# A change to a kernel

A Trainium2 kernel in Tile. Each change is traced through the code before it is run; then its result is given, and at the end why.

## The inputs

From the reference program:

~~~python
D_MODEL = 1024
BATCH = 1
SEQ = 256
DEPTH = 1
GRID_W = 64
CTX_LEN = 256
EPS = 1e-6
DN_HEADS = 4
DN_DK = 128
DN_DV = 128
DN_KEY = DN_HEADS * DN_DK
DN_VAL = DN_HEADS * DN_DV
DN_CONV = 3
CHUNK = 64
SC_WIDTH = 512
SC_CONV = 3
FN_GROUPS = 4
FN_GROUP_DIM = 128
FN_WIDTH = FN_GROUPS * FN_GROUP_DIM
N_BRANCH = 3
D_FF = ((8 * D_MODEL // 3 + 255) // 256) * 256
IN_SIZES = (2 * DN_KEY + DN_VAL, DN_VAL, 4 * DN_HEADS, 3 * SC_WIDTH, FN_WIDTH)
N_IN = 2 * DN_KEY + DN_VAL + DN_VAL + 4 * DN_HEADS + 3 * SC_WIDTH + FN_WIDTH
DEPTH_2 = 2
HEAD_DIM = 64
ROPE_BASE = 10000.0
CHUNK_2 = 128
D_RET = D_MODEL // 2
D_MLSTM = D_MODEL // 2
H_RET = D_RET // HEAD_DIM
H_MLSTM = D_MLSTM // HEAD_DIM
CONV_W = 3
AB_IN = 4 * D_RET + 4 * D_MLSTM + 4 * H_MLSTM
AB_SPLITS = tuple(int(s) for s in np.cumsum([D_RET] * 4 + [D_MLSTM] * 4))
H_ATTN = D_MODEL // HEAD_DIM
H_KV = 4
GQA_G = H_ATTN // H_KV
WINDOW = 128
BLK = 128
ATTN_IN = D_MODEL + 2 * H_KV * HEAD_DIM
def setup_inputs(seed=0):
    out = dict(first_inputs(seed))
    for name, value in second_inputs(seed + 1).items():
        if name != "x":
            out[name + "_2"] = value
    return out
def setup_inputs(seed=0):
    import zlib
    import numpy as np
    out = dict(_drawn_inputs(seed))
    spreads = {}
    factors = {'ctx': 12.032,
     'c_ctx': 20.693,
     'norm1_g': 6.198,
     'dn_a_log': 2.978,
     'dn_onorm_g': 35.307,
     'b_gate': 8.0,
     'norm2_g': 8.0,
     'final_g': 2.683,
     'norm_w_2': 5.555,
     'ret_norm_w_2': 8.0,
     'mlstm_conv_b_2': 64.0,
     'mlstm_norm_w_2': 46.26,
     'attn_q_norm_w_2': 21.458,
     'attn_k_norm_w_2': 8.0,
     'attn_sink_2': 8.0}
    for name, (base, spread) in spreads.items():
        noise = np.random.default_rng([zlib.crc32(name.encode()), seed]).standard_normal(out[name].shape)
        drawn = base * np.exp(spread * noise) if base else spread * noise
        out[name] = jnp.asarray(drawn.astype(out[name].dtype))
    for name, factor in factors.items():
        out[name] = (out[name] * factor).astype(out[name].dtype)
    return out
~~~

## The kernel

This version passes the check below. Parts that the changes do not touch are left out, as marked.

~~~python
import heapq
import math
from contextlib import ExitStack
import numpy as np
import concourse.bass as bass
import concourse.tile as tile
from concourse import mybir
F32 = mybir.dt.float32
F32R = mybir.dt.float32r
I32 = mybir.dt.int32
BF16 = mybir.dt.bfloat16
AF = mybir.ActivationFunctionType
ALU = mybir.AluOpType
AX = mybir.AxisListType
PSUM = bass.MemoryType.PSUM
P = 128
T = 256
KD = 8
NFF = 22
FFG = ((0, 8), (8, 8), (16, 6))
PE_MODS = ()
SUMMED = 3
EPS = 1e-6
MAGIC = float(0x5F3759DF)
ROWS = (("c", 1024), ("c_ctx", 1024), ("c_2", 1024), ("c_ctx_2", 1024),
        ("dt_bias", 8), ("a_log", 8), ("lg", 16), ("sink", 16))
COLS = (("b_mod", 48), ("norm1", 8), ("conv", 36), ("onorm", 1), ("scconv", 12), ("b_gate", 24),
        ("norm2", 8), ("final", 8), ("ada_b", 96), ("norm_w", 32), ("retw", 4), ("mconv", 24),
        ("mconvb", 8), ("gate_b", 1), ("mlw", 4), ("qnw", 1), ("knw", 1), ("qnw_s", 1), ("knw_s", 1), ("cvec", 16), ("cvec_2", 16))
def _offsets(spec):
    out, o = {}, 0
    for n, w in spec:
        out[n] = (o, w)
        o += w
    return out, o
ROW_OFF, NROW = _offsets(ROWS)
COL_OFF, NCOL = _offsets(COLS)
def _log1p_coefficients(deg):
    k = np.arange(200)
    e = 0.5 * (1 + np.cos(np.pi * (k + 0.5) / 200))
    f = np.log1p(e) / e
    c = np.polynomial.chebyshev.Chebyshev.fit(2 * e - 1, f, deg, domain=[-1, 1])
    p = c.convert(kind=np.polynomial.Polynomial)
    q = np.polynomial.Polynomial([0.0])
    base = np.polynomial.Polynomial([-1.0, 2.0])
    for i, a in enumerate(p.coef):
        q = q + a * base ** i
    return [float(v) for v in q.coef]
L1P = _log1p_coefficients(10)
def constants():
    f = np.float32
    t = np.arange(P)
    le = (t[:, None] <= t[None, :])
    ge = (t[:, None] >= t[None, :])
    gt = (t[:, None] > t[None, :])
    lt = (t[:, None] < t[None, :])
    ident = np.eye(P)
    ones = np.ones((P, P))
    diff = t[None, :] - t[:, None]
    df = np.stack([np.maximum(diff, 0)] + [128 * n + diff for n in (1, 2, 3)], 1)
    db = np.stack([np.maximum(-diff, 0)] + [128 * n - diff for n in (1, 2, 3)], 1)
    half = np.zeros((P, 2))
    half[:64, 0] = 1
    half[64:, 1] = 1
    pos = np.arange(T)
    inv = (10000.0 ** (-np.arange(16, dtype=f) / 16)).astype(f)
    ang = np.concatenate([(pos // 64).astype(f)[None, :] * inv[:, None],
                          (pos % 64).astype(f)[None, :] * inv[:, None]], 0)
    cos, sin = np.cos(ang), np.sin(ang)
    cosf = np.concatenate([cos, cos, cos, cos], 0)
    sinf = np.concatenate([-sin, sin, -sin, sin], 0)
    s = 1.0 / math.sqrt(T * P)
    al = 2 * np.pi * np.outer(pos, pos) / T
    dft = np.stack([np.concatenate([np.cos(al[i * P:(i + 1) * P]), np.sin(al[i * P:(i + 1) * P])], 1)
                    for i in range(2)], 1)
    ac = 2 * np.pi * np.outer(t, t) / P
    cc = np.stack([np.cos(ac) * s, -np.sin(ac) * s], 1)
    win = np.stack([np.where(t[None, :] > t[:, None], -1e30, 0.0),
                    np.where(t[:, None] > t[None, :], -1e30, 0.0)], 1)
    lsel = np.zeros((P, P))
    pmask = np.zeros((P, 4))
    for d in range(2):
        for h in range(8):
            lsel[32 * d + h, 64 * (h % 2):64 * (h % 2) + 64] = 1
            pmask[32 * d + h, h // 2] = 1
    blocks = [("ident", ident), ("ones", ones), ("le", le), ("ge", ge), ("gt", gt), ("lt", lt),
              ("df", df), ("db", db), ("half", half), ("cos", cosf), ("sin", sinf), ("dft", dft),
              ("cc", cc), ("win", win), ("lsel", lsel), ("pmask", pmask)]
    groups = (("ident", "ones", "le", "ge", "gt", "lt", "half", "lsel", "pmask"), ("dft",), ("cc",),
              ("df", "db"), ("cos", "sin"), ("win",))
    table = {n: np.asarray(a, dtype=f).reshape(P, -1) for n, a in blocks}
    off, o, arrs = {}, 0, []
    for g in groups:
        start = o
        for n in g:
            off[n] = (o, table[n].shape[1], start)
            o += table[n].shape[1]
            arrs.append(table[n])
        off[g] = (start, o - start, start)
    return off, np.ascontiguousarray(np.concatenate(arrs, 1))
CONST_OFF, CONST = constants()
BASE = ("ident", "ones", "le", "ge", "gt", "lt", "half", "lsel", "pmask")
TICK, RINGS = 10240 / 3, ("g", "s")
class VTile:
    def __init__(self, tag, shape, dt):
        self.tag, self.shape, self.dt = tag, list(shape), dt
        self.cells = int(np.prod(shape[1:])) if tag != "dram" else int(np.prod(shape))
        self.log, self.ops, self.real, self.end, self.slot, self.prev = [], [], None, 0.0, None, None
def _groups(side):
    out, cur = [], None
    for tok in side.replace("(", " ( ").replace(")", " ) ").split():
        if tok == "(":
            cur = []
        elif tok == ")":
            out.append(cur)
            cur = None
        elif cur is None:
            out.append([tok])
        else:
            cur.append(tok)
    return out
class View:
    def __init__(self, vt, a, chain, dt):
        self.vt, self.a, self.chain, self.dt = vt, a, chain, dt
        self.shape = a.shape
    def _to(self, a, op, dt=None):
        assert a.base is not None
        return View(self.vt, a, self.chain + (op,), dt or self.dt)
    def __getitem__(self, k):
        return self._to(self.a[k], lambda r: r[k])
    def rearrange(self, pattern, **d):
        lhs, rhs = (_groups(s) for s in pattern.split("->"))
        shape, names = [], []
        for g, n in zip(lhs, self.a.shape):
            known = int(np.prod([d[x] for x in g if x in d] or [1]))
            for x in g:
                shape.append(d[x] if x in d or len(g) > 1 and x in d else n // known)
                names.append(x)
        a = self._view(self.a, shape)
        order = [names.index(x) for g in rhs for x in g]
        a = a.transpose(order)
        it, out = iter(a.shape), []
        for g in rhs:
            out.append(int(np.prod([next(it) for _ in g])))
        return self._to(self._view(a, out), lambda r: r.rearrange(pattern, **d))
    @staticmethod
    def _view(a, shape):
        b = a.view()
        b.shape = tuple(shape)
        return b
    def unsqueeze(self, i):
        return self._to(np.expand_dims(self.a, i), lambda r: r.unsqueeze(i))
    def to_broadcast(self, shape):
        return self._to(np.broadcast_to(self.a, shape), lambda r: r.to_broadcast(shape))
    def bitcast(self, dt):
        return self._to(self.a.view(), lambda r: r.bitcast(dt), dt)
    def real(self):
        r = self.vt.real
        for f in self.chain:
            r = f(r)
        return r
class Engine:
    def __init__(self, rec, name):
        self.rec, self.name = rec, name
    def __getattr__(self, method):
        return lambda *args, **kw: self.rec.add(self.name, method, args, kw)
class Room:
    def __init__(self, n, parts):
        self.parts = parts
        self.slots = [[None, 0, [(0.0, None)] * parts] for _ in range(n)]
    def find(self, vt, t):
        best = None
        for i, (dt, _, parts) in enumerate(self.slots):
# ... lines 174 to 194 left out
    def take(self, vt, t):
        _, _, i, k = self.find(vt, t)
        s = self.slots[i]
        if None not in s[2]:
            s[0], s[1] = vt.dt, s[1] + 1
        vt.prev = max(s[2][k:k + vt.size], key=lambda q: q[0])[1]
        s[2] = s[2][:k] + [None] * vt.size + s[2][k + vt.size:]
        vt.slot = (i, k, s[1])
    def give(self, vt, op):
        i, k, _ = vt.slot
        s = self.slots[i]
        s[2] = s[2][:k] + [(vt.end, op)] * vt.size + s[2][k + vt.size:]
# ... lines 207 to 209 left out
class Recorder:
    ENGINES = ("tensor", "vector", "scalar", "gpsimd", "sync")
    SLACK = {"tensor": 640.0, "vector": 127.0, "scalar": 145.0, "gpsimd": 150.0, "sync": 0.0}
    def __init__(self, slots):
        self.slots, self.ops, self.tiles, self.masks = slots, [], [], {}
        self.bases, self.lanes = {}, {}
        for e in self.ENGINES:
            setattr(self, e, Engine(self, e))
    def tile(self, tag, shape, dt=F32):
        vt = VTile(tag, shape, dt)
        self.tiles.append(vt)
        key = tuple(shape)
        if key not in self.bases:
            self.bases[key] = np.empty(key, np.float32)
        return View(vt, self.bases[key].view(), (), dt)
# ... lines 225 to 241 left out
    def add(self, eng, method, args, kw):
        op = Op()
        op.i, op.eng, op.method, op.args, op.kw = len(self.ops), eng, method, args, kw
        op.succ, op.npred, op.vts, op.ready = {}, 0, [], 0.0
        outs = [args[0]] + ([kw["accum_out"]] if "accum_out" in kw else [])
# ... lines 247 to 250 left out
        for v, w in acc:
# ... lines 252 to 256 left out
            for e in vt.log:
                o, ow, a0, a1, am = e
                if o is not op and (w or ow) and a0 < p1 and p0 < a1 and am & m:
                    same = o.eng == eng
                    lat = 0.0 if same and (eng == "tensor" or not ow) else o.lat
                    if op.i not in o.succ:
                        op.npred += 1
# ... lines 264 to 272 left out
    def cost(self, op):
# ... lines 274 to 276 left out
        psum = any(v.vt.tag in ("g", "s") for v in src)
        op.nbytes, op.lat = 0, self.SLACK[e]
        if op.method == "dma_start":
            op.nbytes = 4 * int(np.prod(out.shape))
            op.dur = 1040.0 if e == "gpsimd" else 60.0
        elif e == "tensor":
            m = int(np.prod(src[0].shape[1:]))
            n = int(np.prod(src[1].shape[1:])) if op.method == "matmul" else 0
# ... lines 285 to 297 left out
        else:
            op.dur = 120 + (1.0 if op.method == "memset" else 3.33) * n
    def mark(self, start, lane="products"):
        self.lanes.setdefault(lane, []).append((start, len(self.ops) - 1))
    def ranks(self):
        rank, then = [0.0] * len(self.ops), {}
        for lane in self.lanes.values():
            for (_, last), (first, _) in zip(lane, lane[1:]):
# ... lines 306 to 318 left out
    def order(self):
        ops, room, load, cap = self.ops, {}, {}, {}
# ... lines 321 to 331 left out
        for k, (n, at, most) in self.peak.items():
# ... lines 333 to 337 left out
        at = {e: 0.0 for e in self.ENGINES}
# ... lines 339 to 360 left out
        while len(out) < len(ops):
# ... lines 362 to 445 left out
            if i == front:
                while front < len(ops) and done[front]:
                    front += 1
                wake = {k for k in blocked if blocked[k]}
# ... lines 450 to 465 left out
    def issue(self, nc, pools):
        m = lambda v: v.real() if isinstance(v, View) else v
        pages = {}
        for op in self.order():
            for vt in op.vts:
# ... lines 471 to 473 left out
                if vt.kind == "page":
                    page, part, epoch = vt.slot
                    if pages.get(page, (None, None))[0] != epoch:
                        pages[page] = epoch, pool.tile([P, PAGE], vt.dt, tag=f"page_{page}", name="page", bufs=1)
                    o = part * (PAGE // PARTS)
                    vt.real = pages[page][1][:, o:o + vt.cells]
                    if len(vt.shape) > 2:
                        d = dict(zip("abcd", vt.shape[1:]))
                        vt.real = vt.real.rearrange(f"p ({' '.join(d)}) -> p {' '.join(d)}", **d)
                else:
                    tag = f"{vt.tag}_{len(self.tiles) + op.i if vt.slot is None else vt.slot[0]}"
                    vt.real = pool.tile(vt.shape, vt.dt, tag=tag, name=tag, bufs=1)
            getattr(getattr(nc, op.eng), op.method)(*[m(a) for a in op.args], **{k: m(v) for k, v in op.kw.items()})
class Pair:
    def __init__(self, H, L):
        self.H, self.L = H, L
    def __getitem__(self, s):
        return Pair(self.H[s], self.L[s])
class Builder:
    def __init__(self, A, out, taps=None, stop=99):
        self.nc = Recorder(SLOTS)
        self.A, self.out, self.taps, self.stop = A, out, taps or {}, stop
        self.kept, self.nkept = self.nc.tile("kept", (P, 768)), 0
        self.junk = self.nc.tile("junk", (P, 1024), BF16)
    def tap(self, name, ap):
        if name in self.taps:
            self.nc.sync.dma_start(self.taps[name], ap)
    def b4(self, shape=(4, T), dt=F32):
        return self.nc.tile("b4", (P, *shape), dt)
    def b2(self, shape=(512,), dt=F32):
        return self.nc.tile("b2", (P, *shape), dt)
    def b1(self, shape=(T,), dt=F32):
        return self.nc.tile("b1", (P, *shape), dt)
    def act(self, n=8):
        ts = [self.b4() for _ in range((n + 3) // 4)]
        return [ts[k // 4][:, k % 4] for k in range(n)]
    def load_act(self, name):
        ts = [self.b4() for _ in range(2)]
        for i in range(2):
            self.nc.sync.dma_start(ts[i], self.A[name][:, 4 * i:4 * i + 4])
        return [ts[k // 4][:, k % 4] for k in range(KD)]
    def pair(self, n=8):
        H = [self.b4(dt=F32R) for _ in range((n + 3) // 4)]
        L = [self.b4(dt=F32R) for _ in range((n + 3) // 4)]
        return Pair([H[k // 4][:, k % 4] for k in range(n)], [L[k // 4][:, k % 4] for k in range(n)])
    def tiny(self, n, dt=F32):
        w = 16 if n <= 16 else 64
        return self.nc.tile(f"y{w}", (P, w), dt)[:, :n]
    def keep(self, shape, name):
        n = int(np.prod(shape))
        a = self.kept[:, self.nkept:self.nkept + n]
        self.nkept += n
        assert self.nkept <= self.kept.shape[1]
        if len(shape) == 1:
            return a
        d = dict(zip("abcd", shape))
        return a.rearrange(f"p ({' '.join(d)}) -> p {' '.join(d)}", **d)
    def psum(self):
        return self.nc.tile("s", (P, 512))
    def load_const(self, group, tag=None):
        o, w, _ = CONST_OFF[group]
        t = self.nc.tile(tag or ("b4" if w > 512 else "b2" if w > 256 else "b1"), (P, w))
        self.nc.sync.dma_start(t, self.A["const"][:, o:o + w])
        for n in group:
            self.const[n] = (t, CONST_OFF[n][0] - CONST_OFF[n][2], CONST_OFF[n][1])
    def c(self, name):
        t, o, w = self.const[name]
        return t[:, o:o + w]
    def col(self, name, i=0, n=1):
        o, w = COL_OFF[name]
        return self.cols[:, o + i:o + i + n]
    def newton(self, src, n, mul, add, outscale=1.0, out=None):
        nc = self.nc
# ... lines 547 to 559 left out
    def log1p_exp_neg_abs(self, x, mk):
        nc = self.nc
        a, e, acc = mk(), mk(), mk()
        nc.vector.scalar_tensor_tensor(a, x, -1.0, x, ALU.mult, ALU.max)
        nc.scalar.activation(e, a, AF.Exp, scale=-1.0)
        nc.vector.tensor_scalar(acc, e, L1P[-1], None, ALU.mult)
        for k in range(len(L1P) - 2, -1, -1):
            nc.vector.scalar_tensor_tensor(acc, acc, L1P[k], e, ALU.add, ALU.mult)
        return acc, e
    def split(self, src, H, L):
        self.nc.scalar.activation(H, src, AF.Copy)
        self.nc.vector.tensor_sub(L, src, H.bitcast(F32))
    def chunk(self, name, idx, n=1024):
        nc = self.nc
        raw = nc.tile("raw", (P, n))
        nc.sync.dma_start(raw, self.A[name][idx])
        H = nc.tile("wh", (P, n), F32R)
        nc.scalar.activation(H, raw, AF.Copy)
        L = nc.tile("wl", (P, n), F32R)
        nc.vector.tensor_sub(L, raw, H.bitcast(F32))
        return H, L
    def mm(self, ps, l, r, first=True, last=True, **k):
        self.nc.tensor.matmul(ps, l, r, start=first, stop=last, skip_group_check=True, **k)
    def mm3(self, ps, w, H, L, x, k, first, last):
        self.mm(ps, H[:, w], x.H[k], first, False)
        self.mm(ps, H[:, w], x.L[k], False, False)
        self.mm(ps, L[:, w], x.H[k], False, last)
    def gemm(self, name, idxs, xs, epi, nk=KD):
        ch = [self.chunk(name, i, nk * P) for i in idxs]
        for s, x in enumerate(xs):
            ps = self.nc.tile("g", (P, len(idxs), T))
            at = len(self.nc.ops)
            for j, (H, L) in enumerate(ch):
                for k in range(nk):
                    self.mm3(ps[:, j], slice(k * P, k * P + P), H, L, x, k, k == 0, k == nk - 1)
            self.nc.mark(at)
            epi(s, ps)
    def gemm4(self, name, idx, xs, epi):
        H, L = self.chunk(name, idx)
        for s, x in enumerate(xs):
            ps = self.nc.tile("g", (P, 2, T))
            at = len(self.nc.ops)
            for j in range(2):
                for k in range(4):
                    self.mm3(ps[:, j], slice((j * 4 + k) * P, (j * 4 + k + 1) * P), H, L, x, k, k == 0, k == 3)
            self.nc.mark(at)
            epi(s, ps)
    def gemm_tok(self, name, j, xs, epi):
        ch = [self.chunk(name, 2 * j + i) for i in range(2)]
        for s, x in enumerate(xs):
            ps = self.nc.tile("g", (P, 2, 256))
            at = len(self.nc.ops)
            for tt in range(2):
                t = slice(tt * P, tt * P + P)
                for k in range(KD):
                    H, L = ch[k // 4]
                    w = slice((k % 4) * 256, (k % 4 + 1) * 256)
                    self.mm(ps[:, tt], x.H[k][:, t], H[:, w], k == 0, False)
                    self.mm(ps[:, tt], x.L[k][:, t], H[:, w], False, False)
                    self.mm(ps[:, tt], x.H[k][:, t], L[:, w], False, k == KD - 1)
            self.nc.mark(at)
            epi(s, ps)
    def mod(self, name, vec, bias, srcs, tag="modw"):
        nc, n = self.nc, len(srcs)
        out = self.keep((n, 8), f"{name}{vec}")
        for j in range(8):
            w = nc.tile(tag, (P, 1024))
            nc.sync.dma_start(w, self.A[name][vec * 8 + j])
            for s in range(n):
                nc.vector.scalar_tensor_tensor(self.junk, w, 1.0, srcs[s], ALU.mult, ALU.mult,
                                               accum_out=out[:, s, j:j + 1])
        for s in range(n):
            nc.vector.tensor_tensor(out[:, s], out[:, s], bias[:, vec * 8:vec * 8 + 8], ALU.add)
        return [out[:, s] for s in range(n)]
    def mod_rows(self, name, vec, bias, cols):
        nc = self.nc
        out = self.keep((2, 8), f"{name}{vec}")
        ps = [self.psum() for _ in range(2)]
        for k in range(KD):
            w = self.b4((1024,))
            nc.sync.dma_start(w, self.A[name][vec * 8 + k])
            for i in range(2):
                self.mm(ps[i][0:2], cols[:, k], w[:, 512 * i:512 * i + 512], k == 0, k == KD - 1)
        r = self.b4((1024,))[0:2]
        nc.scalar.activation(r[:, 0:512], ps[0][0:2], AF.Copy)
        nc.vector.tensor_copy(r[:, 512:1024], ps[1][0:2])
        pt = self.psum()
        for j in range(8):
            nc.tensor.transpose(pt[:, 2 * j:2 * j + 2], r[:, j * P:j * P + P], self.c("ident")[0:2, 0:2])
        for s in range(2):
            nc.vector.tensor_tensor(out[:, s], pt[:, 0:16].rearrange("p (j s) -> p j s", s=2)[:, :, s],
                                    bias[:, vec * 8:vec * 8 + 8], ALU.add)
        return [out[:, s] for s in range(2)]
    def silu_cols(self, name):
        nc, cv, th = self.nc, self.col(name, 0, 16), self.tiny(16)
        nc.scalar.activation(th, cv, AF.Tanh, scale=0.5)
        nc.vector.scalar_tensor_tensor(th, th, 1.0, cv, ALU.add, ALU.mult)
        nc.vector.tensor_scalar(cv, th, 0.5, None, ALU.mult)
        return cv.rearrange("p (k s) -> p k s", s=2)
    def gain(self, scale, g, name):
        o = self.keep((8,), name)
        self.nc.vector.scalar_tensor_tensor(o, scale, 1.0, g, ALU.add, ALU.mult)
        return o
    def load_rows(self, names):
        nc = self.nc
        out = []
        for n in names:
            o, w = ROW_OFF[n]
            r = self.b4((w,))
            nc.sync.dma_start(r, self.A["rows"][:, o:o + w].partition_broadcast(P))
            th = self.b4((w,))
            nc.scalar.activation(th, r, AF.Tanh, scale=0.5)
            nc.vector.scalar_tensor_tensor(th, th, 1.0, r, ALU.add, ALU.mult)
            nc.vector.tensor_scalar(r, th, 0.5, None, ALU.mult)
            out.append(r)
        return out
    def inv_rms(self, x):
        nc = self.nc
        ps = self.psum()
        acc = None
        for q in range(4):
# ... lines 681 to 687 left out
            if q >= SUMMED - 1:
                for j in range(2):
                    for tt in range(2):
                        self.mm(ps[:, tt:tt + 1], (acc if q < SUMMED else sq)[:, j, tt * P:tt * P + P],
                                self.c("ones")[:, 0:1], q == max(SUMMED - 1, 0) and j == 0 and tt == 0, q == 3 and j == 1)
        r = self.newton(ps[:, 0:2], 2, 1.0 / 1024, EPS)
        pr = self.psum()
        for tt in range(2):
            self.mm(pr[:, tt * P:tt * P + P], r[:, tt:tt + 1].to_broadcast([P, P]), self.c("ident"))
        return pr[:, 0:T]
    def modulated(self, x, A, sh):
        nc = self.nc
        R = self.inv_rms(x)
        h = self.pair()
        for k in range(KD):
            t = self.b1()
            nc.vector.scalar_tensor_tensor(t, x[k], A[:, k:k + 1], R, ALU.mult, ALU.mult)
            nc.scalar.activation(h.H[k], t, AF.Identity, bias=sh[:, k:k + 1])
            nc.vector.scalar_tensor_tensor(h.L[k], t, sh[:, k:k + 1], h.H[k].bitcast(F32), ALU.add, ALU.subtract)
        return h
    def residual(self, x, g, i0):
        def f(s, ps):
            for j in range(ps.shape[1]):
                k = i0 + j
                self.nc.vector.scalar_tensor_tensor(x[s][k], ps[:, j], g[s][:, k:k + 1], x[s][k], ALU.mult, ALU.add)
        return f
    def conv(self, src, w, rows, out, bias=None):
        nc = self.nc
        v = lambda a: a.rearrange("p (r t) -> p r t", r=rows)
        n = T // rows
        if bias is None:
            nc.scalar.activation(out, src, AF.Copy, scale=w[1])
        else:
            nc.scalar.activation(out, src, AF.Identity, scale=w[1], bias=bias)
        o, s = v(out), v(src)
        nc.vector.scalar_tensor_tensor(o[:, :, 1:n], s[:, :, 0:n - 1], w[0], o[:, :, 1:n], ALU.mult, ALU.add)
        nc.vector.scalar_tensor_tensor(o[:, :, 0:n - 1], s[:, :, 1:n], w[2], o[:, :, 0:n - 1], ALU.mult, ALU.add)
    def silu2(self, src, out, scale=0.5):
        nc = self.nc
        th = self.b1()
        nc.scalar.activation(th, src, AF.Tanh, scale=scale)
        nc.vector.scalar_tensor_tensor(out, th, 1.0, src, ALU.add, ALU.mult)
    def ffn(self, wi, wo, hs, xs, gs, aside=lambda q: None):
        nc = self.nc
        for q, (k0, nk) in enumerate(FFG):
            gts = [self.pair(nk) for _ in hs]
            n = [0] * len(hs)
            def epi_in(s, ps):
                u, g = self.b1(), self.b1()
                self.silu2(ps[:, 0], u)
                nc.vector.scalar_tensor_tensor(g, u, 0.5, ps[:, 1], ALU.mult, ALU.mult)
                self.split(g, gts[s].H[n[s]], gts[s].L[n[s]])
                n[s] += 1
            for k in range(k0, k0 + nk):
                self.gemm(wi, (2 * k, 2 * k + 1), hs, epi_in)
            aside(q)
            for m in range(0, 8, 2):
                self.gemm(f"{wo}{q}", (m, m + 1), gts, self.residual(xs, gs, m), nk)
    def setup(self):
        nc, A = self.nc, self.A
        self.const = {}
        self.cols = nc.tile("cols", (P, NCOL))
        nc.sync.dma_start(self.cols, A["cols"])
        o = ROW_OFF["dt_bias"][0]
        self.small = nc.tile("small", (P, NROW - o))
        nc.sync.dma_start(self.small, A["rows"][:, o:].partition_broadcast(P))
        self.load_const(BASE, "const")
        self.xt = nc.tile("x", (P, KD, T))
        nc.sync.dma_start(self.xt, A["x"])
        self.x = [self.xt[:, k] for k in range(KD)]
        for n in ("conv", "mconv", "mconvb", "onorm", "retw", "mlw", "b_gate"):
            c = self.col(n, 0, COL_OFF[n][1])
            nc.vector.tensor_scalar(c, c, 0.5, None, ALU.mult)
    def row(self, name):
        o, w = ROW_OFF[name]
        o -= ROW_OFF["dt_bias"][0]
        return self.small[:, o:o + w]
    def block1(self):
        nc, x, col = self.nc, self.x, self.col
        self.c1 = self.load_rows(("c", "c_ctx"))
        bm = col("b_mod", 0, 48)
        cv = self.silu_cols("cvec")
        sc1, csc1 = self.mod_rows("w_mod", 1, bm, cv)
        sh1, csh1 = self.mod("w_mod", 0, bm, self.c1, "b4")
        A1 = self.gain(sc1, col("norm1", 0, 8), "A1")
        A1c = self.gain(csc1, col("norm1", 0, 8), "A1c")
        hx = self.modulated(x, A1, sh1)
        hc = self.modulated(self.load_act("ctx"), A1c, csh1)
        self.load_const(("dft",))
        self.load_const(("cc",))
        self.delta_project(hx, hc)
        (g1,) = self.mod("w_mod", 2, bm, self.c1[:1])
        if self.stop <= 1:
                return
        self.delta_systems()
        if self.stop <= 2:
                return
        zs = self.b4()
        def epi_z(i):
            def f(s, ps):
                for j in range(2):
                    self.silu2(ps[:, j], zs[:, i + j])
            return f
# ... lines 791 to 802 left out
        for i in range(8):
            if i % 2 == 0:
                g0 = [None, None]
                def epi_g0(s, ps):
                    for j in range(2):
                        g0[j] = self.b1()
                        nc.scalar.activation(g0[j], ps[:, j], AF.Tanh, scale=0.5, bias=col("b_gate", i + j))
                self.gemm("w_gate", (16 + i, 17 + i), (hx,), epi_g0)
                def epi_dn(s, ps):
                    for j in range(2):
                        t = self.b1()
                        nc.vector.scalar_tensor_tensor(t, g0[j], 1.0, ps[:, j], ALU.add, ALU.mult)
                        nc.vector.tensor_add(part[i + j], part[i + j], t)
                        self.split(part[i + j], mg.H[i + j], mg.L[i + j])
# ... lines 817 to 819 left out
        for i in range(0, 8, 2):
            self.gemm("w_o", (i, i + 1), (mg,), self.residual((x,), (g1h,), i))
        self.tap("x_mix", self.xt)
        if self.stop <= 3:
            return
# ... lines 825 to 830 left out
        def mods(*vs):
            for v in vs:
                if v in PE_MODS:
                    self.m2[v] = self.mod_rows("ada_w", v, ba, cv2)[:2 if v < 8 else 1]
                else:
                    self.m2[v] = self.mod("ada_w", v, ba, self.c2 if v < 8 else self.c2[:1])
        self.mods = mods
        self.ffn("w_ffn_in", "w_ffn_out", (h2,), (x,), (g2,), lambda q: mods(*((1, 0), (2,), ())[q]))
        R = self.inv_rms(x)
        for k in range(KD):
            nc.vector.scalar_tensor_tensor(x[k], x[k], col("final", k), R, ALU.mult, ALU.mult)
        self.tap("x_b1", self.xt)
    def delta_project(self, hx, hc):
        nc = self.nc
# ... lines 845 to 848 left out
        def part(i0, which, off):
            def epi(s, ps):
                pt = self.psum()
                for j in range(2):
                    y, u = self.b1(), self.b1()
# ... lines 854 to 856 left out
                    for tt in range(2):
                        o = (tt * 2 + j) * P
                        nc.tensor.transpose(pt[:, o:o + P], u[:, tt * P:tt * P + P], self.c("ident"))
                for tt in range(2):
                    t = (0 if s else 2) + tt
                    dst = (self.ktok[t], self.vtok[t], qtok[tt])[which]
                    nc.scalar.activation(dst[:, i0:i0 + 2].rearrange("p h d -> p (h d)"),
                                         pt[:, tt * 2 * P:tt * 2 * P + 2 * P], AF.Copy)
            return epi
        self.gemm("w_ba", (0,), (hx, hc), self.delta_gates())
        for which, off in ((0, 4), (1, 8), (2, 0)):
# ... lines 868 to 872 left out
            toks, dstT = (self.ktok, self.kT) if which == 0 else (qtok, self.qT)
            n, lo = len(toks), 0 if which == 0 else 4
            for t, tok in enumerate(toks):
                sq = self.b2((4, P))
# ... lines 877 to 880 left out
            for t, tok in enumerate(toks):
                nc.vector.tensor_tensor(tok, tok, r[:, 4 * t:4 * t + 4].unsqueeze(2).to_broadcast([P, 4, P]),
                                        ALU.mult)
                pt = self.psum()
                for h in range(4):
                    nc.tensor.transpose(pt[:, h * P:h * P + P], tok[:, h], self.c("ident"))
                nc.scalar.activation(dstT[t].rearrange("p h t -> p (h t)"), pt, AF.Copy)
        self.tap("ktok0", self.ktok[0])
        self.tap("vtok2", self.vtok[2])
        self.tap("qT1", self.qT[1])
    def delta_gates(self):
# ... lines 892 to 894 left out
        def epi(s, ps):
            f = self.b1()
            nc.scalar.activation(f[0:16], ps[0:16, 0], AF.Copy)
            pt = self.psum()
            for tt in range(2):
                nc.tensor.transpose(pt[:, tt * 16:tt * 16 + 16], f[0:16, tt * P:tt * P + P],
                                    self.c("ident")[0:16, 0:16])
            o = 0 if s else 2
            nc.scalar.activation(ba[:, o:o + 2].rearrange("p t c -> p (t c)"), pt[:, 0:32], AF.Copy)
            done.append(s)
            if len(done) == 2:
                self.delta_gates_close(ba)
        return epi
    def delta_gates_close(self, ba):
# ... lines 909 to 932 left out
        ps = self.psum()
        fl = lambda a: a.rearrange("p t h -> p (t h)")
        for d, (inc, exc) in enumerate((("le", "gt"), ("ge", "lt"))):
            for q, m in enumerate((inc, exc, "ones")):
                self.mm(ps[:, q * 32 + d * 16:q * 32 + d * 16 + 16], self.c(m), fl(self.g[:, d]))
        self.eg = self.keep((3, 2, 4, 4), "eg")
        nc.scalar.activation(self.eg.rearrange("p a d t h -> p (a d t h)"), ps[:, 0:96], AF.Exp)
    def delta_systems(self):
        nc = self.nc
        self.Aall = [[self.b4((8, P)) for _ in range(2)] for _ in range(2)]
        self.Asys = [[self.Aall[d][t // 2][:, 4 * (t % 2):4 * (t % 2) + 4] for t in range(4)] for d in range(2)]
        self.attn = [[None, None], [None, None]]
        bc = lambda a: a.unsqueeze(1).to_broadcast([P, 4, P])
        fl = lambda a: a.rearrange("p h d -> p (h d)")
        h4 = lambda a: a.rearrange("p (h d) -> p h d", h=4)
        def decays(t, d, rows, cols):
            r, D = self.b2((4, P)), self.b2((4, P))
            nc.vector.tensor_tensor(r, bc(self.c(cols)), self.g[:, d, t].unsqueeze(2).to_broadcast([P, 4, P]),
                                    ALU.mult)
            ps = self.psum()
            self.mm(ps, self.c(rows), fl(r))
            nc.scalar.activation(fl(D), ps, AF.Exp)
            return D
        for t in range(4):
# ... lines 957 to 959 left out
            for d, (inc, exc, m) in enumerate((("le", "gt", "gt"), ("ge", "lt", "lt"))):
                D = decays(t, d, inc, exc)
                A = self.Asys[d][t]
# ... lines 963 to 975 left out
        ps = self.psum()
# ... lines 977 to 981 left out
    def delta_inverse(self):
        nc = self.nc
        d1 = nc.tile("dram", (2, 4, 16, 32, 32))
# ... lines 985 to 1005 left out
        d2 = nc.tile("dram", (2, 2, 4, 16, 32, 32))
# ... lines 1007 to 1017 left out
    def delta_levels(self, d, t, Tm, Um):
        nc = self.nc
        A, s0 = self.Asys[d][t], d * 16 + t * 4
        U = self.b2((4, P))
# ... lines 1022 to 1027 left out
        ps, ps2 = self.psum(), self.psum()
# ... lines 1029 to 1044 left out
        ps, ps2 = self.psum(), self.psum()
# ... lines 1046 to 1048 left out
            self.mm(ps2[a, 256 + h * 64:256 + h * 64 + 64], U[a, h, a], self.c("ident")[a, a], tile_position=(ta, ta))
# ... lines 1050 to 1059 left out
    def delta_scan(self):
        nc = self.nc
        S = [self.b2((4, P)) for _ in range(2)]
# ... lines 1063 to 1067 left out
        def heads(lhs, rhs):
            ps = self.psum()
            for h in range(4):
                self.mm(ps[:, h * P:h * P + P], lhs[:, h], rhs[:, h])
            return ps
# ... lines 1073 to 1126 left out
                nc.tensor.transpose(pt[:, h * P:h * P + P], o[i][:, h], self.c("ident"))
# ... lines 1128 to 1137 left out
        def epi_u(j):
            def f(s, ps):
                nc.scalar.activation(fu[:, :, 256 * j:256 * j + 256], ps, AF.Copy)
            return f
# ... lines 1142 to 1144 left out
        dft = self.c("dft").rearrange("p (t n) -> p t n", t=2)
        cc = self.c("cc").rearrange("p (a n) -> p a n", a=2)
# ... lines 1147 to 1159 left out
                def epi_g(s, ps):
                    for j in range(2):
                        gt[j] = self.b1()
                        nc.scalar.activation(gt[j], ps[:, j], AF.Tanh, scale=0.5,
                                             bias=self.col("b_gate", gate0 + i + j))
                def epi(s, ps):
                    for j in range(2):
                        t = self.b1() if add else part[i + j]
                        nc.vector.scalar_tensor_tensor(t, gt[j], 1.0, ps[:, j], ALU.add, ALU.mult)
                        if add:
                            nc.vector.tensor_add(part[i + j], part[i + j], t)
# ... lines 1171 to 1175 left out
        def epi_cx(m):
            def f(s, ps):
                a, u = self.b1(), self.b1()
                nc.scalar.activation(a, ps[:, 0], AF.Copy)
                nc.vector.tensor_tensor(u, a, ps[:, 1], ALU.mult)
                self.conv(u, [self.col("scconv", m * 3 + q) for q in range(3)], 4, y4[:, m])
            return f
        def epi_b(m):
            def f(s, ps):
                for j in range(2):
                    u = self.b1()
                    nc.vector.tensor_tensor(u, y4[:, m + j], ps[:, j], ALU.mult)
                    self.split(u, ys.H[m + j], ys.L[m + j])
            return f
# ... lines 1190 to 1194 left out
    def layer0(self):
# ... lines 1196 to 1200 left out
        A = [self.gain(sc[i], nw(0, 0), f"A_l0_{i}") for i in range(2)]
# ... lines 1202 to 1208 left out
        cols = self.mlstm_project(hs)
# ... lines 1210 to 1221 left out
        A = [self.gain(sc[i], nw(0, 1), f"A_l0f_{i}") for i in range(2)]
        hs = [self.modulated(xs[s], A[s], sh[s]) for s in range(2)]
        self.ffn("f2_in0_", "f2_out0_", hs, xs, g2, lambda q: self.mods(*((7, 6), (8, 10), (9, 11))[q]))
    def swapped(self, src, n):
        sw = self.b4((n, T))
        for a, b in ((0, 32), (32, 0), (64, 96), (96, 64)):
            self.nc.gpsimd.dma_start(sw[a:a + 32], src[b:b + 32])
        return sw
    def retention(self, hs):
# ... lines 1231 to 1234 left out
                def epi(s, ps):
                    nc.scalar.activation(dst[s][:, i:i + 2].rearrange("p a t -> p (a t)"),
                                         ps.rearrange("p a t -> p (a t)"), AF.Copy, scale=scale)
# ... lines 1238 to 1245 left out
            def epi(s, ps):
                for tt in range(2):
                    nc.scalar.activation(v[tt + (0 if s else 2)][:, 256 * j:256 * j + 256], ps[:, tt], AF.Copy)
            self.gemm_tok("ab_rv", j, hs, epi)
        for i in (0, 2):
            def epi(s, ps):
                for j in range(2):
                    self.silu2(ps[:, j], rg[s][:, i + j])
# ... lines 1254 to 1257 left out
        for p in range(4):
# ... lines 1259 to 1261 left out
            for e in range(2):
                X = self.ret_decay(2 * p + e)
# ... lines 1264 to 1307 left out
        for p in range(4):
            R = self.psum()
            for t in range(4):
                nc.tensor.transpose(R[:, t * P:t * P + P], rx[t][:, p * P:p * P + P], self.c("ident"))
# ... lines 1312 to 1318 left out
    def ret_decay(self, h):
        nc = self.nc
        X, E = self.b4((8, P)), self.b2((4, P))
# ... lines 1322 to 1338 left out
    def mlstm_project(self, hs):
        nc = self.nc
        gi, gf = self.b2(), self.b2()
        R = slice(0, 40)
        def epi_g(s, ps):
            t = slice(256 * (1 - s), 256 * (2 - s))
            gb = self.col("gate_b")
            nc.scalar.activation(gi[R, t], ps[0:40, 0], AF.Identity, bias=gb[0:40])
            nc.scalar.activation(gf[R, t], ps[64:104, 0], AF.Identity, bias=gb[64:104])
# ... lines 1348 to 1351 left out
                def epi(s, ps):
                    for j in range(2):
                        yv, ct = self.b1(), base + i + j
                        self.conv(ps[:, j], [self.col("mconv", ct * 3 + a) for a in range(3)], 1, yv,
                                  bias=self.col("mconvb", ct))
                        self.silu2(yv, dst[s][:, i + j], 1.0)
# ... lines 1358 to 1362 left out
            def epi(s, ps):
                for tt in range(2):
                    nc.scalar.activation(v[tt + (0 if s else 2)][:, 4 * j:4 * j + 4, 0:64],
                                         ps[:, tt].rearrange("p (h d) -> p h d", h=4), AF.Copy)
            self.gemm_tok("ab_mv", j, hs, epi)
        for i in (0, 2):
            def epi(s, ps):
                nc.scalar.activation(mo[s][:, i:i + 2].rearrange("p a t -> p (a t)"),
                                     ps.rearrange("p a t -> p (a t)"), AF.Tanh, scale=0.5)
            self.gemm("ab_in", (20 + i, 21 + i), hs, epi)
        return q, k, v, mo, self.mlstm_gates(gi, gf, R)
    def mlstm(self, q, k, v, mo, cols):
# ... lines 1375 to 1388 left out
        C = [[None] * 4, [None] * 4]
# ... lines 1390 to 1410 left out
            nc.vector.tensor_scalar(far[:, d], self.c(("gt", "lt")[d]), 1e30, None, ALU.mult)
        for h in range(8):
# ... lines 1413 to 1415 left out
            S = self.psum()
# ... lines 1417 to 1480 left out
    def mlstm_gates(self, gi, gf, R):
        nc = self.nc
        full = lambda: self.b2()
        l1p, _ = self.log1p_exp_neg_abs(gf[R], lambda: full()[R])
# ... lines 1485 to 1492 left out
        def run(a, d, t):
            r = a[32 * d:32 * d + 8]
            lo = t * P
            if d == 0:
                return r[:, lo:lo + P]
            return r[:, lo + P - 1::-1] if lo == 0 else r[:, lo + P - 1:lo - 1:-1]
        for t in range(4):
            for d in range(2):
                nc.vector.tensor_tensor_scan(run(bb, d, t), self.c("ones")[32 * d:32 * d + 8], run(lf, d, t), 0.0,
                                             ALU.mult, ALU.add)
# ... lines 1503 to 1517 left out
        PM, NM, W = full(), full(), full()
# ... lines 1519 to 1526 left out
                nc.tensor.transpose(ps[:, i * 40:i * 40 + 40], src[R, t * P:t * P + P], self.c("ident")[0:40, 0:40])
            nc.vector.tensor_copy(acol[:, t], ps[:, 0:40])
            nc.scalar.activation(ex[:, t].rearrange("p a r -> p (a r)"), ps[:, 40:160], AF.Exp)
        MH, ML = self.b2(dt=F32R)[R], self.b2(dt=F32R)[R]
        self.split(M[R], MH, ML)
        idr = nc.tile("idr", (P, P), F32R)
        nc.vector.tensor_copy(idr, self.c("ident"))
# ... lines 1534 to 1543 left out
            self.mm(ps[:, 0:16], self.c("lsel")[rows], rd[rows].rearrange("p a b -> p (a b)"), tile_position=(32 * d, 0))
            nc.scalar.activation(dec[:, d].rearrange("p t a -> p (t a)"), ps[:, 0:16], AF.Copy)
        return acol, ex, MH, ML, dec, idr
    def layer1(self):
# ... lines 1548 to 1552 left out
        A = [self.gain(sc[i], nw(1, 0), f"A_l1_{i}") for i in range(2)]
# ... lines 1554 to 1562 left out
        A = self.gain(sc, nw(1, 1), "A_l1f")
# ... lines 1564 to 1567 left out
    def attention(self, hx, hc, g1):
# ... lines 1569 to 1576 left out
        def sums(dst, ps, pcol):
            sq = self.b2((2, T))
            nc.scalar.activation(dst, ps, AF.Copy)
            nc.scalar.activation(sq, ps, AF.Square)
            for j in range(2):
                for tt in range(2):
                    o = pcol(j, tt)
                    self.mm(o, sq[:, j, tt * P:tt * P + P], self.c("half"))
        k = [self.b4()[:, 0:2] for _ in range(2)]
        kb = self.b4((2, 512))
        def epi_k(s, ps):
            sums(k[s], ps, lambda j, tt: pk[:, (2 * s + tt) * 4 + 2 * j:(2 * s + tt) * 4 + 2 * j + 2])
        self.gemm("at_in", (8, 9), (hx, hc), epi_k)
        v = [self.b1() for _ in range(4)]
        def epi_v(s, ps):
            for tt in range(2):
                nc.scalar.activation(v[2 * s + tt], ps[:, tt], AF.Copy)
# ... lines 1594 to 1596 left out
            def epi_q(s, ps):
                sums(q[m // 4][:, m % 4:m % 4 + 2], ps,
                     lambda j, tt: pq[:, tt * 16 + 2 * (m + j):tt * 16 + 2 * (m + j) + 2])
            self.gemm("at_in", (m, m + 1), (hx,), epi_q)
        def expand(r, n):
            x = self.b4((16, 64))[:, 0:n]
            nc.vector.tensor_copy(x, r.unsqueeze(2).to_broadcast([P, n, 64]))
            return x.rearrange("p h d -> p (h d)")
        rk = self.newton(pk[:, 0:16], 16, 1.0 / 64, EPS)
        rkx = expand(rk, 16)
        for s in range(2):
            R = self.psum()
# ... lines 1609 to 1611 left out
                    nc.tensor.transpose(R[:, j * T + tt * P:j * T + tt * P + P], rkx[:, o:o + P], self.c("ident"))
# ... lines 1613 to 1620 left out
        for a in range(2):
            for j in range(0, 4, 2):
                R = self.psum()
# ... lines 1624 to 1631 left out
        for a in range(2):
            y = self.pair(4)
            for qt in range(2):
                PT = [[self.b4((2, 4, P)) for _ in range(2)] for _ in range(2)]
# ... lines 1636 to 1664 left out
                            nc.tensor.transpose(pt[:, t * P:t * P + P], pr[e][:, t * P:t * P + P], self.c("ident"))
# ... lines 1666 to 1680 left out
    def roped(self, src, tab, R, dst):
        nc = self.nc
        sw = self.b2((2, T))
        for a, b in ((0, 32), (32, 0), (64, 96), (96, 64)):
            nc.gpsimd.dma_start(sw[a:a + 32], src[b:b + 32])
        t = self.b2((2, T))
        bc = lambda w: w.unsqueeze(1).to_broadcast([P, 2, T])
        nc.vector.tensor_tensor(t, src, bc(tab[0]), ALU.mult)
        nc.vector.tensor_tensor(sw, sw, bc(tab[1]), ALU.mult)
        nc.vector.tensor_add(t, t, sw)
        nc.vector.tensor_tensor(dst, t, R, ALU.mult)
PAGE, PARTS, SPARE, LEAD = 1040, 4, 4, 30e3
SIZES = {"b4": ("page", 4), "b2": ("page", 2), "b1": ("page", 1)}
SLOTS = {"page": 32, "modw": 2, "raw": 4, "wh": 4, "wl": 4, "y16": 8, "y64": 8, "g": 3, "s": 5}
def build(tc, A, out, taps=None, stop=99):
# ... lines 1696 to 1702 left out
    with ExitStack() as es:
        es.enter_context(tc.manual_schedule())
        pool = lambda name, **k: es.enter_context(tc.tile_pool(name=name, bufs=1, **k))
        sb, ps = pool("sbuf"), pool("psum", space=PSUM)
        b.nc.issue(tc.nc, {"sbuf": sb, "g": ps, "s": ps, "dram": pool("scratch", space=bass.MemoryType.DRAM)})
def _cols(a):
    a = np.asarray(a).reshape(-1, P)
    return a.T
def _tiles(w):
    k, m = w.shape
    return w.reshape(k // P, P, m // P, P).transpose(2, 1, 0, 3).reshape(m // P, P, k)
def _tok(w):
    return w.reshape(2, 4, P, -1, 256).transpose(3, 0, 2, 1, 4).reshape(-1, P, 1024)
def _four(w):
    return _tiles(w).reshape(4, 2, P, 512).transpose(0, 2, 1, 3).reshape(4, P, 1024)
# ... lines 1718 to 1758 left out
    gt = _tiles(i["w_gate"][0])
# ... lines 1760 to 1778 left out
    def ffn(name_i, name_o, wi, wo):
        a = _tiles(wi)
        o[name_i] = np.stack([a[:NFF], a[NFF:]], 1).reshape(2 * NFF, P, 1024)
        for q, (k0, nk) in enumerate(FFG):
            o[f"{name_o}{q}"] = _tiles(wo[k0 * P:(k0 + nk) * P])
# ... lines 1784 to 1787 left out
def kernel(**inputs):
# ... lines 1789 to 1792 left out
    A = {n: nc.dram_tensor(f"in_{n}", a.shape, mybir.dt.from_np(a.dtype), kind="ExternalInput").ap()
         for n, a in arrays.items()}
    out = nc.dram_tensor("out", (P, KD, T), F32, kind="ExternalOutput").ap()
# ... lines 1796 to 1801 left out
~~~

## The check

Each version is built for the chip and then run in the instruction-level simulator with its race detector on. The run must end, and the outputs must be finite and agree with the reference within bounds. A version can fail by a data race, a semaphore race, a deadlock, NaN or inf, wrong values, a read of memory that it has not written, or a refusal by the build. The simulator fills memory that was never written with NaN and refuses most reads of bytes that still belong to an earlier tile. Tile gives a tile its slot at its first write; tiles of one tag take their slots in the order in which the code first writes them, while other ready work may be reordered; a deadlock over slots is found when the kernel is built. The race detector takes semaphore waits and drains, with what follows from them, as order. Queue order serves between TensorE's matmuls and transposes, except in the row-tile case below; on another engine it does not order a compute instruction's write after an earlier compute instruction's read, whatever the distance. It also counts as data races, when nothing orders them, two engines on one PSUM bank and 32-partition quadrant, reads included; two matmuls from different row tiles of one tiling mode into one bank and quadrant; and two Pool instructions in which different Q7 cores both read or both write the same 16 partitions, the cores being counted from each operand's start partition. A wait on an engine's compute instruction covers its earlier compute instructions. Most reads of SBUF or PSUM bytes last written under another tensor's name are refused, padding included.

## Change 1, to the kernel above

~~~diff
--- before.py
+++ after.py
@@ -634,18 +634,20 @@
     def mod_rows(self, name, vec, bias, cols):
         nc = self.nc
         out = self.keep((2, 8), f"{name}{vec}")
-        ps = [self.psum() for _ in range(2)]
+        ps = self.psum()
+        rows = [slice(64 * i, 64 * i + 2) for i in range(2)]
         for k in range(KD):
             w = self.b4((1024,))
             nc.sync.dma_start(w, self.A[name][vec * 8 + k])
             for i in range(2):
-                self.mm(ps[i][0:2], cols[:, k], w[:, 512 * i:512 * i + 512], k == 0, k == KD - 1)
-        r = self.b4((1024,))[0:2]
-        nc.scalar.activation(r[:, 0:512], ps[0][0:2], AF.Copy)
-        nc.vector.tensor_copy(r[:, 512:1024], ps[1][0:2])
+                self.mm(ps[rows[i]], cols[:, k], w[:, 512 * i:512 * i + 512], k == 0, k == KD - 1)
+        r = self.b2()
+        nc.scalar.activation(r[rows[0]], ps[rows[0]], AF.Copy)
+        nc.vector.tensor_copy(r[rows[1]], ps[rows[1]])
         pt = self.psum()
         for j in range(8):
-            nc.tensor.transpose(pt[:, 2 * j:2 * j + 2], r[:, j * P:j * P + P], self.c("ident")[0:2, 0:2])
+            i = rows[j // 4]
+            nc.tensor.transpose(pt[:, 2 * j:2 * j + 2], r[i, j % 4 * P:j % 4 * P + P], self.c("ident")[i, i])
         for s in range(2):
             nc.vector.tensor_tensor(out[:, s], pt[:, 0:16].rearrange("p (j s) -> p j s", s=2)[:, :, s],
                                     bias[:, vec * 8:vec * 8 + 8], ALU.add)
~~~

### Trace

1. The diff has one hunk, in `mod_rows`.
 - `ps` goes from two "s" tiles to one [128, 512] fp32 tile, which is 2 KiB, one bank.
 - `rows` is new: `slice(0, 2)` and `slice(64, 66)`.
 - The matmul output moves from `ps[i][0:2]` to `ps[rows[i]]`.
 - `r` goes from a 1024-wide b4 row block to a 512-wide b2 tile. Half 0 sits in partitions 0-1 and half 1 in partitions 64-65.
 - The two evacuations write `r[rows[0]]` (ScalarE) and `r[rows[1]]` (VectorE).
 - The eight transposes read `r[i, ...]` and `ident[i, i]`, where `i = rows[j // 4]`. They still write columns 2j to 2j+1 of one `pt` tile.

2. Is the function still executed? `PE_MODS = ()` turns it off inside `mods`, but `block1` has `sc1, csc1 = self.mod_rows("w_mod", 1, bm, cv)`. It therefore runs once, and its output feeds `A1` and `A1c`. The change is live.

3. Shapes and values of the matmuls.
 - `cols[:, k]` is [128, 2], so K=128 and M=2. `w[:, 512*i:512*i+512]` is [128, 512], so N=512, one full bank.
 - Trip k=0: i=0 writes partitions 0-1 with start, and i=1 writes partitions 64-65 with start. Trip k=3 has neither flag. Trip k=7 carries stop for both.
 - Does the second start wipe the first group's accumulation bits? The Trainium skill's PSUM page says that a first matmul clears bits over the bank times the 32-partition quadrants it writes. i=0 touches quadrant 0 and i=1 touches quadrant 2. The groups interleave i=0, i=1 over k, but never share a quadrant, so both sums survive.

4. Are these two matmul streams from different row tiles? Both contract over all 128 partitions, starting at partition 0. They differ only in the output's start partition, 0 against 64, which makes them different column tiles. Partition 64 is a legal column start. The call gives no `tile_position`, while some other printed calls do. The operands' start partitions fix the position (0, 64), but how the builder fills in the default is not printed. No printed line refuses it.

5. Evacuation.
 - `nc.scalar.activation(r[rows[0]], ps[rows[0]], AF.Copy)` reads quadrant 0 of the bank. `nc.vector.tensor_copy(r[rows[1]], ps[rows[1]])` reads quadrant 2.
 - Could the two engines collide on the shared bank? The check counts bank and quadrant, and these are different quadrants.
 - Even if a ScalarE read of quadrant 0 after the k=7, i=0 matmul coincided with the k=7, i=1 matmul, that matmul writes quadrant 2. That is again a different quadrant.
 - Each reader has a read-after-write dependency on its own matmuls.

6. Unwritten bytes: `r` is written only in partitions 0-1 and 64-65, 512 columns each. For j=0 the transpose reads `r[0:2, 0:128]`; for j=3, `r[0:2, 384:512]`; for j=4, `r[64:66, 0:128]`; for j=7, `r[64:66, 384:512]`. All are covered. The `ident` block at [64:66, 64:66] is the 2 by 2 identity and comes from the loaded constant. Logical column j*128 of the old row maps to half j//4 at (j%4)*128, which matches the split of `w`. The values are right if the order holds.

7. Row tiles of the transposes. A transpose here is `out = in.T @ identity`, with K equal to the partition count of `in`.
 - j=0..3: `in` starts at partition 0 with K=2, so the instruction uses the row tile at row 0. The output is `pt[:, 0:8]`, all 128 partitions.
 - j=4..7: `in` starts at partition 64 with K=2, so it uses the row tile at row 64. The output is `pt[:, 8:16]`, all 128 partitions.
 - In the old code all eight used `r[0:2]` and `ident[0:2, 0:2]`, one row tile throughout. Now two row tiles of the same shape, hence one tiling mode, write the same `pt` bank in all four quadrants.

8. Does anything order j=3 before j=4, or the reverse?
 - Columns 0-7 and 8-15 are disjoint, so there is no address overlap. Even if `add` records a bank-level edge, its latency line reads `same and (eng == "tensor" or not ow)`, so two tensor instructions are scheduled by queue order.
 - j=0..3 wait on the ScalarE copy and j=4..7 on the VectorE copy. Neither copy reads `pt` or follows a transpose, so the wait at j=4 says nothing about the completion of j=0..3.
 - The first outside reader of `pt` is the `tensor_tensor` into `out[:, s]`, which comes after all eight.
 - Is queue order enough? The Trainium skill on PSUM states that different row tiles cannot access one PSUM bank at the same time and that software must synchronise them. It measured such writes raising the collision error, or giving silently wrong sums at 1-2 columns per matmul, and these transposes write two columns each. The check's rule excludes queue order across row tiles. No semaphore sits between two TensorE instructions here, so the pair (j=3, j=4) is unordered.

9. Could the scheduler put something between the groups that waits on TensorE and so orders them? `order` is partly left out, so the issue sequence cannot be read off. The printed dependencies demand no such instruction, and the two copies become ready at nearly the same time. An accidental chain (a TensorE instruction waiting on another engine that itself waited on the first group) is possible but not built in.

10. Remaining places. `b2` replaces a larger `b4` slice, and one "s" tile is dropped, so space shrinks. The VectorE and ScalarE operands start at 0 or 64, and their inputs and outputs match in partitions. The read of `pt[:, 0:16]` stays unchanged.

11. Weighing. The accumulation, the shared bank of `ps` and the evacuation hold, because they split by quadrant. The transposes do not: row tiles at 0 and 64 both write all quadrants of `pt`, with nothing but queue order between them. The forecast is a PSUM race between the transposes j=0..3 and j=4..7. A builder refusal over the default tile position is the lesser possibility, and an accidental ordering by the schedule lesser still.

Verdict before the run: it fails with a data race (chance of passing: 14 in 100).

### Result

The version failed with a data race.

~~~text
PsumBankConflict: PSUM bank conflict (core 0): PE WRITE(s_2_251) and the earlier PE WRITE(s_2_251) both use PSUM bank 2, partitions 0-31, and nothing orders them: the earlier instruction is PE instruction #36 and engine PE is only synchronized with PE instructions through #24. PSUM collision: two Tensor Engine matmuls from different row tiles (stationary operands at SBUF partitions 0 and 64, tiling mode 32x128) write the same PSUM bank quadrant (partitions 0-127 and 0-127) without ordering. The PE array runs different row tiles of one tiling mode concurrently; on trn2 this is NRT error 1004 (PSUM_COLLISION) at 4 or more fp32 columns per matmul and silently wrong sums at 1-2 columns.
Prior Instruction I-257 :  PE Matmult out=[dt.float32@s_2_251_set+6:[[512, 128], [1, 2]]] in=[dt.float32@const_3212_107_set:[[902, 2], [1, 2]], dt.float32@page_199_set+904:[[1040, 2], [1, 128]]] start_tensor_calc=True stop_tensor_calc=True is_transpose=True tile_size=(32, 128) tile_position=(0, 0) 
Current Instruction I-262 :  PE Matmult wait:S[DVE_49]>=47 out=[dt.float32@s_2_251_set+8:[[512, 128], [1, 2]]] in=[dt.float32@const_3212_107_set+57792:[[902, 2], [1, 2]], dt.float32@page_199_set+67080:[[1040, 2], [1, 128]]] start_tensor_calc=True stop_tensor_calc=True is_transpose=True tile_size=(32, 128) tile_position=(64, 0) 
~~~

## Trying a fix

Steps 7 and 8 found this: I-257 and I-262 are the transposes from partitions 0 and 64, both writing `s_2_251` in bank 2, with PE synchronized only through #24. A repair must give each row tile its own bank; the one `pt` is the fault.

~~~diff
--- before.py
+++ after.py
@@ -645,11 +645,14 @@
         nc.scalar.activation(r[rows[0]], ps[rows[0]], AF.Copy)
         nc.vector.tensor_copy(r[rows[1]], ps[rows[1]])
-        pt = self.psum()
+        pt = [self.psum() for _ in range(2)]
         for j in range(8):
-            i = rows[j // 4]
-            nc.tensor.transpose(pt[:, 2 * j:2 * j + 2], r[i, j % 4 * P:j % 4 * P + P], self.c("ident")[i, i])
+            i, o = rows[j // 4], j % 4
+            nc.tensor.transpose(pt[j // 4][:, 2 * o:2 * o + 2], r[i, o * P:o * P + P], self.c("ident")[i, i])
         for s in range(2):
-            nc.vector.tensor_tensor(out[:, s], pt[:, 0:16].rearrange("p (j s) -> p j s", s=2)[:, :, s],
-                                    bias[:, vec * 8:vec * 8 + 8], ALU.add)
+            for i in range(2):
+                b = vec * 8 + 4 * i
+                nc.vector.tensor_tensor(out[:, s, 4 * i:4 * i + 4],
+                                        pt[i][:, 0:8].rearrange("p (j s) -> p j s", s=2)[:, :, s],
+                                        bias[:, b:b + 4], ALU.add)
         return [out[:, s] for s in range(2)]
     def silu_cols(self, name):
~~~

Each `pt[i]` is a full bank written by one row tile, and both are live together until their adds, so the two groups cannot share a bank. Each add reads one PSUM tile and fills four of the eight columns. The call again takes three "s" tiles, as before the change, of five slots. The remaining risk is the changed issue order exposing another conflict in the left-out scheduler, which seems small. Chance of passing: 88 in 100.

The patched version passed the check.

The run confirms the cure: the program passes with one bank tile per row tile, and the patch keeps the shared `ps` and b2 `r`. Its source adds no wait; the waits of the built program are not printed. It was not run on a chip. It gives up the one "s" tile that the change saved and takes four adds for two. "must give each row tile its own bank" is too strong: synchronising the groups would serve. "both are live together" is not guaranteed: `pt[1]` may take its slot after `pt[0]` is released, whose adds then order the two.

## Why change 1 failed

The Trainium skill's PSUM page gives the hazard: different row tiles cannot access one bank at the same time, two row tiles of one tiling mode collide in one bank and quadrant, and software has to synchronise them. The check does not count queue order as that synchronisation. Disjoint columns do not help. Before the change all eight transposes read `r[0:2]` and `ident[0:2, 0:2]`, one row tile, for which queue order serves. A chip may well give wrong sums here; that page's measurement is for matmuls.

The trace in hindsight. The forecast was right, and by the true cause: steps 7 and 8 decided it and hold.

Settled doubts: step 9's accidental chain does not cover the pair, since the message finds nothing that orders it; the step itself rested on the left-out `order`. Step 4's doubt about the default position is gone: the build accepted the kernel and set the transposes' positions from the operands. Steps 3 to 5 on the shared `ps` are in line with the patched version's pass.

To carry over. When a change moves a TensorE operand to another start partition, derive the row tile of each matmul or transpose and check that no two row tiles of one tiling mode write one PSUM bank and quadrant with only queue order between them; different column tiles of one bank, as in `ps[rows[i]]`, are a separate case.
